# A change to a kernel

A Trainium2 kernel in raw Bass. Each change is traced through the code before it is run; then its result is given, and at the end why.

## The inputs

From the reference program:

~~~python
D_MODEL = 2048
BATCH = 1
SEQ = 256
DEPTH = 1
N_MEM = 256
D_MIX = D_MODEL
GROUP_W = D_MIX // 4
GLA_HEADS = 4
GLA_DV = GROUP_W // GLA_HEADS
GLA_DK = GLA_DV // 2
GLA_QK = GLA_HEADS * GLA_DK
GLA_V = GLA_HEADS * GLA_DV
GLA_RANK = 16
GLA_GATE_NORM = 16.0
GLA_CHUNK = 64
FNET_GROUPS = 4
FNET_CH = GROUP_W // FNET_GROUPS
HY_W = GROUP_W
HY_ORDER = 2
HY_BANDS = 16
HY_EMB = 2 * HY_BANDS + 1
HY_FFN = 64
HY_DECAY_SLOW = -math.log(1e-2) / 1.5
HY_DECAY_FAST = -math.log(1e-2) / 0.3
SC_W = GROUP_W
SHORT_W = 3
IN_SPLITS = (GLA_QK, GLA_QK, GLA_V, GLA_V, 2 * GLA_RANK, GROUP_W, 3 * HY_W, 3 * SC_W)
D_IN = 2 * GLA_QK + 2 * GLA_V + 2 * GLA_RANK + GROUP_W + 3 * HY_W + 3 * SC_W
XA_HEADS = 4
XA_HD = D_MODEL // XA_HEADS
D_FF = ((8 * D_MODEL // 3 + 255) // 256) * 256
EPS = 1e-6
DEPTH_2 = 2
CHUNK = 64
Q_BLOCK = 128
N_A = DEPTH_2 // 2
N_B = DEPTH_2 - N_A
CONV_E = D_MODEL
CONV_WIDTH = 31
DIFF_HEADS = 8
DIFF_HEAD_DIM = 128
DIFF_V = DIFF_HEADS * 2 * DIFF_HEAD_DIM
def setup_inputs(seed=0):
    out = dict(first_inputs(seed))
    for name, value in second_inputs(seed + 1).items():
        if name != "x":
            out[name + "_2"] = value
    return out
def setup_inputs(seed=0):
    import zlib
    import numpy as np
    out = dict(_drawn_inputs(seed))
    spreads = {}
    factors = {'gla_gk_b': 4.565,
     'gla_norm_g': 8.0,
     'hy_ffn_b1': 8.0,
     'hy_ffn_b2': 7.66,
     'hy_sin_freq': 8.0,
     'grp_norm_g': 3.203,
     'mem_norm_g': 8.0,
     'a_norm_g_2': 4.831,
     'a_dw_b_2': 2.892,
     'a_ln_g_2': 6.014,
     'a_ln_b_2': 6.394,
     'kv_norm_g_2': 5.857,
     'k_norm_g_2': 8.0,
     'b_norm_g_2': 6.071,
     'b_q_norm_g_2': 8.0,
     'b_subln_g_2': 8.0}
    for name, (base, spread) in spreads.items():
        noise = np.random.default_rng([zlib.crc32(name.encode()), seed]).standard_normal(out[name].shape)
        drawn = base * np.exp(spread * noise) if base else spread * noise
        out[name] = __import__('jax').numpy.asarray(drawn.astype(out[name].dtype))
    for name, factor in factors.items():
        out[name] = (out[name] * factor).astype(out[name].dtype)
    return out
~~~

## The kernel

This version passes the check below. Parts that the changes do not touch are left out, as marked.

~~~python
import math
from collections import deque
import numpy as np
import concourse.bass as bass
from concourse import mybir
F32 = mybir.dt.float32
F32R = mybir.dt.float32r
U32 = mybir.dt.uint32
AF = mybir.ActivationFunctionType
AL = mybir.AluOpType
AX = mybir.AxisListType
P = 128
T = 256
D = 2048
# ... lines 15 to 17 left out
CW = 31
LAM_INIT = 0.8 - 0.6 * math.exp(-0.3)
# ... lines 20 to 28 left out
class Queue:
# ... lines 30 to 44 left out
    def dma(self, line, out, in_, *after):
        self.wait(*after)
        line[1] += 16
        self.todo.append(lambda e: e.dma_start(out, in_).then_inc(line[0], 16))
        return line[0], line[1]
# ... lines 50 to 60 left out
        self.ap, self.read = ap, None
def build_program(nc, I, C, out, upto=99, dbg=None):
    base = (nc.sbuf_base + 31) // 32 * 32
    def at(name, kb, shape, dt=F32):
        return nc.alloc_sbuf_tensor_at(name, [P] + shape, dt, offset=base + int(kb * KB))
# ... lines 66 to 69 left out
    pe, act, dve, pool, sp = (Queue(sem(f"s_{n}")) for n in ("pe", "act", "dve", "pool", "sp"))
    X = at("X", 0, [2, D])
    Ahi, Alo = at("Ahi", 16, [16, T], F32R), at("Alo", 32, [16, T], F32R)
    RAW = at("RAW", 48, [4, 2048])
    WHI, WLO = at("WHI", 80, [4, 1024], F32R), at("WLO", 96, [4, 1024], F32R)
    IDN = at("IDN", 112, [128])
    ONE = at("ONE", 112.5, [128])
# ... lines 77 to 80 left out
    AR = 122
    banks = [nc.alloc_psum_tensor(f"ps{i}", [P, 512], F32) for i in range(8)]
    gemm_banks = deque([(Bank(banks[0]), Bank(banks[1])), (Bank(banks[2]), Bank(banks[3]))])
    pa = deque([Bank(banks[4]), Bank(banks[5])])
    pb = deque([Bank(banks[6]), Bank(banks[7])])
    def take(ring):
        b = ring.popleft()
        ring.append(b)
        return b
    def copy_a(o, i, *after, scale=1.0, func=AF.Copy, bias=None, acc=None):
        kw = {} if bias is None else {"bias": bias}
        if acc is not None:
            kw["accum_out"] = acc
        return act(lambda e: e.activation(o, i, func, scale=scale, **kw), *after)
    def copy_v(o, i, *after):
        return dve(lambda e: e.tensor_copy(o, i), *after)
    def tt(o, a, b, op, *after, q=None):
        return (q or dve)(lambda e: e.tensor_tensor(o, a, b, op), *after)
    def ts(o, a, s1, op0, s2, op1, *after, q=None):
        if op1 is None:
            return (q or dve)(lambda e: e.tensor_scalar(o, a, s1, None, op0), *after)
        return (q or dve)(lambda e: e.tensor_scalar(o, a, s1, s2, op0, op1), *after)
    def stt(o, a, s, b, op0, op1, *after):
        return dve(lambda e: e.scalar_tensor_tensor(out=o, in0=a, scalar=s, in1=b, op0=op0, op1=op1), *after)
    def mm(o, l, r, start, stop, *after, signal=False):
        return pe(lambda e: e.matmul(o, l, r, start=start, stop=stop, skip_group_check=True), *after, signal=signal)
# ... lines 107 to 110 left out
    def line(name):
        return [sem(name), 0]
# ... lines 113 to 118 left out
    t_one = pool(lambda e: e.memset(ONE[:, :], 1.0))
# ... lines 120 to 135 left out
    t_msk = pool.dma(line("d_msk"), MSK[:, :], C["masks"])
    b = take(pa)
    t = tr(b.ap[:, 0:48], GRAW[0:48, 0, :], t_id, signal=True, n=48)
    b.read = t_gn = copy_v(GC[:, 0, 0:48], b.ap[:, 0:48], t)
    t_late = {}
    def turn_gains():
        for g0 in (0, 3):
            b = take(pa)
            for g in range(g0, g0 + 3):
                t = tr(b.ap[:, (g - g0) * 128:(g - g0 + 1) * 128], GRAW[:, g, :], t_id, t_g, z0, b.read, signal=g == g0 + 2)
# ... lines 146 to 148 left out
            else:
                b.read = t_late["gc"] = copy_v(GC[:, 3:6, :], b.ap[:, 0:384].rearrange("p (g c) -> p g c", c=128), t)
    where = {name: (g, r) for name, _, _, g, r in GAINS}
    def gain(name, k=0):
        g, r = where[name]
        return GC[:, g, r + k:r + k + 1]
    def tap(j, kt):
        r = j * 16 + kt
        return GC[:, 2 + r // 128, r % 128:r % 128 + 1]
    chunks = []
    def plan(name, c0, w, r0=0, kt=16, n=1, order=None):
        W = I[name]
        W = W[0] if len(W.shape) == 3 else W
        for i in range(n):
            chunks.append((W, c0 + i * w, w, r0, kt, order or list(range(0, kt, 4 if w == 512 else 16))))
# ... lines 164 to 170 left out
    for a, b in ((0, 6), (6, 11)):
# ... lines 172 to 174 left out
        plan("w_down", 0, 512, r0=a * 512, kt=(b - a) * 4, n=4)
# ... lines 176 to 182 left out
    plan("b_w_out_2", 0, 512, n=4)
    pieces, halves = [], []
    for W, c0, w, r0, kt, order in chunks:
        per = 4 if w == 512 else 16
        for k in order:
            src = W[r0 + k * P:r0 + (k + per) * P, c0:c0 + w].rearrange("(k p) c -> p k c", p=P)
            ks = 2 if w == 512 else 16
            for h in range(per // ks):
                halves.append((len(pieces), h * ks * w, ks, w))
# ... lines 192 to 198 stand in the diff
            return
        state["dma"] += 1
        src, per, w = pieces[n]
        dst = RAW[:, n % 4, 0:per * w].rearrange("p (k c) -> p k c", c=w)
        landed[n] = sp.dma(lines[n % 4], dst, src, taken.get(n - 4))
    for _ in range(4):
        load_piece()
    def split_half():
        h = state["split"]
        if h >= len(halves):
            return
        state["split"] += 1
# ... lines 211 to 214 left out
        on_pool = state["pool"]
        lo_at[h] = tt(lo, raw, f(hi), AL.subtract, landed[n], hi_at[h], used.get(h - 4), q=pool if on_pool else dve)
# ... lines 217 to 219 left out
    bg = deque()
    def chunk(xT, ready, consume):
        _, _, w, _, kt, order = chunks[state["chunk"]]
        state["chunk"] += 1
        xhi, xlo = xT
        pair = take(gemm_banks)
        k = 0
        seq = [k0 + j for k0 in order for j in range(4 if w == 512 else 16)]
        while k < kt:
            while state["split"] <= min(state["half"] + 3, len(halves) - 1):
                split_half()
            h = state["half"]
            state["half"] += 1
            ks = halves[h][2]
            hi, lo = (s[:, h % 4, 0:ks * w].rearrange("p (k c) -> p k c", c=w) for s in (WHI, WLO))
            for j in range(ks):
                kk = seq[k + j]
                while kk not in ready:
                    bg.popleft()()
                for t in range(2):
                    o = pair[t].ap[:, 0:w]
                    s = slice(t * P, (t + 1) * P)
                    mm(o, xhi[:, kk, s], hi[:, j, :], k + j == 0, False, hi_at[h], lo_at[h], ready[kk],
                       pair[t].read if k + j == 0 else None)
                    mm(o, xhi[:, kk, s], lo[:, j, :], False, False)
# ... lines 245 to 251 stand in the diff
            b.read = None
        reads = consume([b.ap[:, 0:w] for b in pair], last)
        for b in pair:
            b.read = reads
        return last
    def drain():
        while bg:
            bg.popleft()()
    stat = [8]
    def cols(n):
        if stat[0] + n > 256:
            stat[0] = 8
        stat[0] += n
        return ST[:, stat[0] - n:stat[0]]
    def rstd(ss, width, after):
        n = ss.shape[-1]
        r = cols(n)
        t = ts(r, ss, 1.0 / width, AL.mult, EPS, AL.add, after, q=pool)
        return r, pool(lambda e: e.tensor_tensor(r, r, HALF[:, 0:n], AL.pow), t, t_half)
    def squares(src, junk, ready, free=None):
        ss = cols(2)
        toks = [copy_a(junk[:, t, :], src[:, t, :], ready, free, func=AF.Square, acc=ss[:, t:t + 1]) for t in range(2)]
        r, t = rstd(ss, D, toks)
        return r, t, toks
    def to_T(src, dst, kts, g, ready, free=None, tag=None):
        hi, lo = dst
        done = {}
        for k0 in range(kts[0], kts[1], 2):
            b = take(pa)
            for k in (k0, k0 + 1):
                for t in range(2):
                    o = (k - k0) * T + t * P
                    last = tr(b.ap[:, o:o + P], src(t, k), t_id, ready, b.read, signal=(k > k0 and t == 1))
            if g is None:
                o, i = hi[:, k0:k0 + 2, :], b.ap[:, :].rearrange("p (k c) -> p k c", c=T)
                th = copy_a(o, i, last, free)
                tl = tt(lo[:, k0:k0 + 2, :], i, f(o), AL.subtract, last, th, free)
                done[k0] = done[k0 + 1] = [th, tl]
            else:
                i = [b.ap[:, j * T:(j + 1) * T] for j in range(2)]
                th = [copy_a(hi[:, k0 + j, :], i[j], last, free, t_late.get("gc"), t_gn, scale=g(k0 + j)) for j in range(2)]
                for j in range(2):
                    k = k0 + j
                    done[k] = stt(lo[:, k, :], i[j], g(k), f(hi[:, k, :]), AL.mult, AL.subtract, last, th, free)
            b.read = [done[k0], done[k0 + 1]]
# ... lines 297 to 300 left out
    def add_x(i, xready, S=None):
        def consume(ps, t):
            c = slice(i * 512, (i + 1) * 512)
            r = [tt(X[:, h, c], ps[h], X[:, h, c], AL.add, t, xready) for h in range(2)]
            if S is None:
                return r
            if i == 0:
                S["ss"] = cols(8)
            q = [copy_a(ps[h], X[:, h, c], r[h], func=AF.Square, acc=S["ss"][:, 4 * h + i:4 * h + i + 1]) for h in range(2)]
            if "dst" in S:
                for k in (4 * i, 4 * i + 2):
                    bg.append(lambda k=k: S["T"].update(to_T(nat(X), S["dst"], (k, k + 2), S["gain"], r, S["free"])))
            if i == 3:
                ss = cols(2)
                a = dve(lambda e: e.tensor_reduce(ss, S["ss"].rearrange("p (h c) -> p h c", c=4), AX.X, AL.add), q)
# ... lines 316 to 319 left out
    l_dbg = line("d_dbg") if dbg else None
    def dump(name, ap, *after):
        if dbg and name in dbg:
            dumps.append(sp.dma(l_dbg, dbg[name], ap, *after))
# ... lines 324 to 329 left out
    IDF = at("IDF", AR + 44, [4, T])
    CC = at("CC", AR + 48, [2, 128])
    ALT = at("ALT", AR + 49, [2, 128])
    HX = at("HX", AR + 50, [2, 2, 512])
    U = at("U", AR + 58, [2, 512])
    UP = at("UP", AR + 62, [2, 512])
    UN = at("UN", AR + 66, [2, 512])
    CWB = at("CWB", AR + 70, [3, 512])
    Y = at("Y", AR + 76, [4, 512])
    hT = to_T(nat(X), A, (0, 16), lambda k: gain("norm", k), t_x)
# ... lines 340 to 345 stand in the diff
    W1 = at("W1", AR + 50, [64])
    W2 = at("W2", AR + 50.25, [64])
    FT = at("FT", AR + 50.5, [T])
    S1 = at("S1", AR + 51.5, [T])
    S2 = at("S2", AR + 52.5, [T])
    S3 = at("S3", AR + 53.5, [T])
    W3 = at("W3", AR + 26, [2048])
    DEC = at("DEC", AR + 58, [1024])
    WIN = at("WIN", AR + 62, [1024])
    HF = at("HF", AR + 66, [2, 1024])
    ED = at("ED", AR + 74, [2, 1024])
    t_f = pool.dma(l_f, W1[0:33, :], I["hy_ffn_w1"][0])
    t_f = pool.dma(l_f, W2[0:64, :], I["hy_ffn_w2"][0])
    t_f = pool.dma(l_f, FT[0:33, :], C["feats"])
    t_w3 = pool.dma(line("d_hw3"), W3[0:64, :], I["hy_ffn_w3"][0])
# ... lines 361 to 364 left out
    f_state = {}
    def sine(ps, bias, o, after):
        a = ts(o, ps, bias, AL.add, HFQ, AL.mult, after, t_gc)
        k = ts(S3[0:64, :], o, 1.0 / (2 * math.pi), AL.mult, MAGIC, AL.add, a)
        k = ts(S3[0:64, :], S3[0:64, :], -MAGIC, AL.add, None, None, k)
        for c in (C1, C2, C3):
            a = stt(o, S3[0:64, :], -c, o, AL.mult, AL.add, k, a)
        a = ts(o, o, 3.1415925, AL.min, -3.1415925, AL.max, a)
        return copy_a(o, o, a, func=AF.Sin)
    def filt1():
        b = take(pa)
        t = mm(b.ap[0:64, 0:T], W1[0:33, :], FT[0:33, :], True, True, t_f, b.read, signal=True)
        f_state["h1"] = b.read = sine(b.ap[0:64, 0:T], HB1, S1[0:64, :], t)
    def filt2():
# ... lines 379 to 385 stand in the diff
            dec = I["hy_decay"].flatten()[o * 1024:(o + 1) * 1024].partition_broadcast(P)
            td = pool.dma(l_dec, DEC[:, :], dec, free, t_gc)
            ta = copy_a(DEC[:, :], DEC[:, :], td, func=AF.Abs)
            sk = pool.dma(l_sk, TMP[0:1, 0:512], I["hy_skip"][0, o:o + 1, :], f_state.get("skip"))
            tf = []
            for t in range(2):
                tw = copy_a(WIN[:, :], DEC[:, :], ta, tf, t_c, free, func=AF.Exp, scale=ALT[:, t, 64:65])
                for half in range(2):
                    b = take(pa)
                    tm = mm(b.ap[:, :], S2[0:64, t * P:(t + 1) * P],
                            W3[0:64, o * 1024 + half * 512:o * 1024 + (half + 1) * 512], True, True,
                            f_state["h2"], t_w3, b.read, signal=True)
                    b.read = tt(HF[:, t, half * 512:(half + 1) * 512], b.ap[:, :], WIN[:, half * 512:(half + 1) * 512],
# ... lines 399 to 402 left out
            for t in range(2):
                te.append(tt(ED[:, t, 0:512], HF[:, t, 0:512], HF[:, t, 512:1024], AL.add, tz, free))
                te.append(tt(ED[:, t, 512:1024], HF[:, t, 0:512], HF[:, t, 512:1024], AL.subtract, tz, free))
            ts_ = tt(ED[0:1, 0, 0:512], ED[0:1, 0, 0:512], TMP[0:1, 0:512], AL.add, te, sk)
            f_state["skip"] = ts_
            f_state["ed"] = te + [ts_]
            f_state["reads"] = []
        return go
    def filt4(o, j):
        def go():
            b = take(pa)
            for t in range(2):
# ... lines 415 to 419 left out
                if j == 2:
                    lhs = FD2[:, t, :]
                last = mm(b.ap[:, :], lhs, rhs, t == 0, t == 1, f_state["ed"], t_c, t_l, b.read, signal=t == 1)
            b.read = copy_a(HS[:, o, j, :], b.ap[:, :], last, mix_free)
            f_state["free"] = [last]
            f_state[o, j] = b.read
        return go
    FD2 = at("FD2", AR + 54.5, [2, 128])
    FD4 = at("FD4", AR + 55.5, [2, 128])
# ... lines 429 to 435 stand in the diff
    l_u, l_cw = line("d_u"), line("d_cw")
    m = {"conv": None, "edge": None}
    def shift(ready):
        e0 = dve(lambda e: e.memset(UP[0:1, 0, :], 0.0), m["conv"], m["filt"])
        e1 = dve(lambda e: e.memset(UN[:, 1, :], 0.0), m["conv"], m["filt"])
        pool.dma(l_u, UP[1:P, :, :], U[0:P - 1, :, :], ready, m["conv"], m["filt"])
        pool.dma(l_u, UP[0:1, 1, :], U[P - 1:P, 0, :])
        pool.dma(l_u, UN[0:P - 1, 0, :], U[1:P, 0, :], e1)
        pool.dma(l_u, UN[P - 1:P, 0, :], U[0:1, 1, :])
        return e0, pool.dma(l_u, UN[0:P - 1, 1, :], U[1:P, 1, :])
    def short(dst, edges, ready, w_ready):
# ... lines 447 to 449 left out
        a = tt(dst, U[:, :, :], wb(1), AL.mult, ready, w_ready)
        b = tt(UP[:, :, :], UP[:, :, :], wb(0), AL.mult, tu, w_ready, e0)
        c = tt(UN[:, :, :], UN[:, :, :], wb(2), AL.mult, tu, w_ready)
        a = tt(dst, dst, UP[:, :, :], AL.add, a, b)
        a = tt(dst, dst, UN[:, :, :], AL.add, a, c)
        m["conv"] = a
        return a
    def load_cw(src, c0):
        w = src[0, :, c0:c0 + 512].partition_broadcast(P)
        return pool.dma(l_cw, CWB[:, :, :], w, m["conv"], m["filt"])
    def mixslice(i):
        return MIX[:, :, i * 512:(i + 1) * 512]
    def hy_consume(i):
        def consume(ps, t):
            m["filt"] = m["filt"] or f_state["done"]
            dst = mixslice(2) if i == 0 else HX[:, i - 1, :, :]
            w_ready = load_cw(I["hy_conv_w"], i * 512)
            reads = [copy_a(U[:, h, :], ps[h], t, m["conv"], m["filt"], scale=r1[:, h:h + 1]) for h in range(2)]
            edges = shift(reads)
            def later():
                m["hy", i] = short(dst, edges, reads, w_ready)
            bg.extend([lambda: None, later])
# ... lines 472 to 474 left out
    def finish_filters():
        f_state["done"] = [f_state[1, 4], f_state["free"]]
    bg.append(finish_filters)
    def group_norm(buf, k, ready):
        ss = cols(2)
        toks = [copy_a(TMP[:, h * 512:(h + 1) * 512], buf[:, h, :], ready, m.get("tmp"), func=AF.Square, acc=ss[:, h:h + 1])
# ... lines 481 to 483 left out
        m["g", k] = [ts(buf[:, h, :], buf[:, h, :], r[:, h:h + 1], AL.mult, None, None, t, toks) for h in range(2)]
    def long_conv(src, o, gate, ready, key):
        s = {}
        def spectrum(a):
            def go():
                br, bi = (take(pa), take(pa)) if a == 0 else (take(pb), take(pb))
                for b, j in ((br, a), (bi, 2 + a)):
                    for t in range(2):
                        last = mm(b.ap[:, :], FD[:, t, j * 128:(j + 1) * 128], src[:, t, :], t == 0, t == 1, t_c,
# ... lines 493 to 508 left out
        def back(t):
# ... lines 510 to 543 left out
    def sc_h(ps, t):
# ... lines 545 to 547 left out
        def later():
# ... lines 549 to 557 left out
    def fnet(ps, t):
        r = [copy_a(FU[:, h, :], ps[h], t, m["h1"], scale=r1[:, h:h + 1]) for h in range(2)]
        def part(g):
            def go():
# ... lines 562 to 565 left out
                for s in range(2):
                    last = mm(b.ap[:, :], FU[:, s, g * 128:(g + 1) * 128], FC[:, s, :], s == 0, s == 1, r, t_c, b.read,
                              signal=s == 1)
# ... lines 569 to 585 left out
        bg.extend(part(g) for g in range(4))
# ... lines 587 to 606 left out
    def gla_qk(ps, t):
        drain()
        free = [m["conv"], m["scd"], m["h1"], m["g", 2], m["g", 3]]
# ... lines 610 to 615 left out
        def later():
            for i, dst in ((0, QT), (1, KT_)):
# ... lines 618 to 622 left out
                b.read = g_["qk", i] = copy_a(dst[:, :, :], b.ap[:, :].rearrange("p (a c) -> p a c", c=T), last, free,
                                              scale=0.125 if i == 0 else 1.0)
# ... lines 625 to 627 left out
    def gla_lr(ps, t):
        r = [ts(LR[:, h, :], ps[h], r1[:, h:h + 1], AL.mult, None, None, t, g_["free"]) for h in range(2)]
        def later():
            b = take(pa)
            for d in range(2):
                for s in range(2):
                    last = tr(b.ap[0:16, d * T + s * P:d * T + (s + 1) * P], LR[:, s, d * 16:(d + 1) * 16], r, b.read,
                              signal=(d == 1 and s == 1))
# ... lines 636 to 642 left out
    def gates(d):
# ... lines 644 to 649 left out
        for p_ in range(2):
            s = slice(p_ * T, (p_ + 1) * T)
            bias = gain("gkb", 2 * d + p_)
# ... lines 653 to 656 left out
        b.read = a
# ... lines 658 to 702 left out
        b.read = g_["kn", d] = copy_v(KN[d][:, :], b.ap[:, :], last, g_["free"])
        sc = SCF if d == 0 else SCB
        g_["z", d] = dve(lambda e: e.memset(sc[:, :], 0.0), g_["free"])
    def gla_scores(d):
# ... lines 707 to 709 left out
        for par in range(2):
            b = take(pa)
            r = slice(par * 64, par * 64 + 64)
            for h in (par, 2 + par):
                for c in range(4):
# ... lines 715 to 717 left out
                    last = mm(b.ap[o, n:n + 64], KS[d][r, src], QS[d][r, src], True, True, g_["qs", d], g_["ks", d], b.read,
                              signal=(h == 2 + par and c == 3))
            dst = ch(sc[:, par * T:(par + 1) * T])
            b.read = dve(lambda e, dst=dst, b=b: e.copy_predicated(dst, mask, ch(b.ap[:, 0:T])), last, g_["z", d], t_msk)
            g_["sc", d].append(b.read)
    def gla_states(d):
# ... lines 724 to 726 left out
        for par in range(2):
            for h in range(4):
                for i, c in enumerate(order):
                    if c % 2 == par:
                        r, o = slice(par * 64, par * 64 + 64), slice((h % 2) * 64, (h % 2) * 64 + 64)
                        n = (h // 2) * T + (i // 2) * P
                        last = mm(bs[par].ap[o, n:n + P], KN[d][r, (c // 2) * T + h * 64:(c // 2) * T + (h + 1) * 64],
                                  VV[r, c // 2, h * 128:(h + 1) * 128], True, True, g_["kn", d], g_["v"], bs[par].read,
                                  signal=(h == 3))
# ... lines 736 to 747 left out
    def gla_out(s):
        b = take(pb)
        groups = [[], []]
        for h in range(4):
            for c in (2 * s, 2 * s + 1):
                half = slice((c % 2) * 64, (c % 2) * 64 + 64)
# ... lines 754 to 764 left out
        for terms in groups:
            for i, (c, o, l, r) in enumerate(terms):
                last = mm(o, l, r, c not in begun, False, last if i == 0 else None, g_["sc", 0], g_["sc", 1], g_["qe", 0],
                          g_["qe", 1], [g_["S", d, p_] for d in range(2) for p_ in range(2)], b.read,
                          signal=(i == len(terms) - 1))
# ... lines 770 to 775 left out
        r, t3 = rstd(ss, 128, t2)
        rb = r.unsqueeze(2).to_broadcast([P, 4, 128])
        b.read = tt(sq.rearrange("p (h c) -> p h c", c=128), b.ap[:, :].rearrange("p (h c) -> p h c", c=128), rb,
                    AL.mult, t3, last)
# ... lines 780 to 785 left out
    if dbg:
        drain()
# ... lines 788 to 795 left out
    bg.extend(mix_T(k) for k in (0, 2, 4, 6))
# ... lines 797 to 816 left out
    bg.extend(mem_T(k) for k in range(0, 16, 2))
# ... lines 818 to 824 left out
    def nat_T(ps, t, dst, k0, rs, rt, free):
        r = [copy_a(NT[:, h, :], ps[h], t, a_.get("nt"), rt, scale=rs[:, h:h + 1]) for h in range(2)]
        def later():
# ... lines 828 to 844 left out
    bg.extend(x_T(k) for k in range(0, 16, 2))
    for i in range(4):
        chunk(B, memT, lambda ps, t, i=i: nat_T(ps, t, XK, 4 * i, a_["rm"], a_["rmt"], xk_free))
# ... lines 848 to 853 left out
    SC = 512 ** -0.5
# ... lines 855 to 857 left out
    def attend(h):
        s = {}
        def scores():
            b = take(pa)
            q = [a_["nt_out", 4 * h], a_["nt_out", 4 * h + 2]]
            for t in range(2):
                for j in range(4):
                    last = mm(b.ap[:, t * T:(t + 1) * T], QX[:, 4 * h + j, t * P:(t + 1) * P], XK[:, 4 * h + j, :],
                              j == 0, j == 3, q, [a_["xk", k] for k in range(0, 16, 2)], b.read,
                              signal=(t == 1 and j == 3))
            mx, sm = cols(2), cols(2)
            t1 = dve(lambda e: e.tensor_reduce(mx, b.ap[:, :].rearrange("p (t c) -> p t c", c=T), AX.X, AL.max), last)
            t2 = ts(mx, mx, -SC, AL.mult, None, None, t1)
            es = [copy_a(EX[:, t * T:(t + 1) * T], b.ap[:, t * T:(t + 1) * T], t2, last, a_.get("ex"), m_tmp, func=AF.Exp,
                         scale=SC, bias=mx[:, t:t + 1], acc=sm[:, t:t + 1]) for t in range(2)]
            b.read = es
            t3 = dve(lambda e: e.reciprocal(sm, sm), es)
# ... lines 875 to 884 left out
        def outp(q):
            def go():
                b = take(pb)
                for j in range(2):
                    jj = 2 * q + j
                    for mt in range(2):
                        last = mm(b.ap[:, j * T:(j + 1) * T], XV[:, mt, h * 512 + jj * P:h * 512 + (jj + 1) * P],
                                  PT[:, mt * T:(mt + 1) * T], mt == 0, mt == 1, s["pT"], a_["v"], b.read,
                                  signal=(j == 1 and mt == 1))
                k0 = 4 * h + 2 * q
# ... lines 895 to 910 left out
    if dbg:
        drain()
    dump("x2", X[:, :, :], x_ready)
# ... lines 914 to 917 left out
    t_fa = tt(FA[:, :], GC[:, 1, 56:72], GC[:, 0, 64:80], AL.mult, t_gc, q_done)
    s_ = {"down": xo_done, "ac": None, "gt": None}
    for a, b_ in ((0, 6), (6, 11)):
        ffT = {}
        for i in range(a, b_):
            def gate(ps, t):
                s_["g"] = [copy_a(GT[:, h, :], ps[h], t, s_["gt"], xo_done, S3_["rt"], func=AF.Silu,
                                  scale=S3_["r"][:, h:h + 1]) for h in range(2)]
                return s_["g"]
            def up(ps, t, i=i, a=a, ffT=ffT):
                r = [stt(AC[:, h, :], ps[h], S3_["r"][:, h:h + 1], GT[:, h, :], AL.mult, AL.mult, t, s_["g"], s_["ac"],
                         xo_done) for h in range(2)]
                s_["gt"] = r
                def later():
                    k0 = 4 * (i - a)
                    d = to_T(lambda t, k: AC[:, t, (k - k0) * P:(k - k0 + 1) * P], (Fhi, Flo), (k0, k0 + 4), None, r,
                             s_["down"])
                    ffT.update(d)
                    s_["ac"] = [d[k0], d[k0 + 2]]
                bg.append(later)
                return r
            gu_done = chunk(A, hT, gate)
            gu_done = chunk(A, hT, up)
        if a == 6:
            hT = {}
            S4_ = {"dst": A, "gain": lambda k: FA[:, k:k + 1], "free": [gu_done, t_fa], "T": hT}
        for i in range(4):
            s_["down"] = chunk((Fhi, Flo), ffT, add_x(i, x_ready, S4_ if a == 6 else None))
        x_ready = (dve.sem, dve.count)
    x_ready = S4_["rt"]
    dump("x3", X[:, :, :], x_ready)
    FG = at("FG", AR + 50, [D])
    t_fg = pool.dma(line("d_fg"), FG[:, :], I["final_norm_g"].partition_broadcast(P), s_["down"], s_["ac"], s_["gt"])
    while bg:
        bg.popleft()()
    xT3 = [hT[k] for k in range(16)]
    x1 = [stt(X[:, t, :], X[:, t, :], S4_["r"][:, t:t + 1], FG[:, :], AL.mult, AL.mult, x_ready, t_fg, xT3) for t in range(2)]
    ra, tra, n_ = squares(X, XF, x1)
    tra = tt(ra, ra, S4_["r"], AL.mult, tra)
    dump("x4", X[:, :, :], x1, n_)
    PAD = CW - 1
    YT = at("YT", AR, [16, T + PAD])
    CV = at("CV", AR + 18, [16, T])
    ZT = at("ZT", AR + 34, [16, T])
    TA, TB = at("TA", AR + 50, [2, 512]), at("TB", AR + 54, [2, 512])
    MU, RS = at("MU", AR + 58, [T]), at("RS", AR + 59, [T])
    SQ = at("SQ", AR + 60, [4, T])
    Chi, Clo = at("Chi", AR, [16, T], F32R), at("Clo", AR + 64, [16, T], F32R)
    c_ = {"tb": x1, "cv": {}, "ta": x1, "acc": {}}
    zpad = dve(lambda e: e.memset(YT[:, :, 0:PAD], 0.0), s_["down"])
# ... lines 968 to 979 stand in the diff
            for q in range(2):
                b = take(pa)
                for k in range(2):
                    for s in range(2):
                        last = tr(b.ap[:, k * T + s * P:k * T + (s + 1) * P], TB[:, s, (2 * q + k) * P:(2 * q + k + 1) * P],
                                  r, b.read, signal=(k == 1 and s == 1))
                t = copy_a(dst[:, k0 + 2 * q:k0 + 2 * q + 2, off:off + T], b.ap[:, :].rearrange("p (k c) -> p k c", c=T),
                           last, free)
                b.read = c_[key, k0 + 2 * q] = c_[key, k0 + 2 * q + 1] = t
            c_["tb"] = last
        return later
    for i in range(4):
        def ca(ps, t):
            c_["a"] = [copy_a(TA[:, h, :], ps[h], t, c_["ta"], tra, scale=ra[:, h:h + 1]) for h in range(2)]
            return c_["a"]
        def cb(ps, t, i=i):
            r = [copy_a(TB[:, h, :], ps[h], t, c_["tb"], func=AF.Sigmoid, scale=ra[:, h:h + 1]) for h in range(2)]
# ... lines 997 to 1004 stand in the diff
    def zc(i):
        def consume(ps, t):
            r = [copy_a(TB[:, h, :], ps[h], t, c_["tb"], func=AF.Silu, scale=ra[:, h:h + 1]) for h in range(2)]
            bg.appendleft(nat_T2(ZT, 4 * i, r, "z", 0, s_["down"]))
            return r
        return consume
    def mean(kt):
        if kt == 0:
            c_["mb"] = take(pb)
        b = c_["mb"]
        last = mm(b.ap[:, 0:T], ONE[:, :], CV[:, kt, :], kt == 0, kt == 15, c_["acc", kt], t_one, b.read if kt == 0 else None,
                  signal=kt == 15)
        if kt == 15:
            b.read = c_["mu"] = ts(MU[:, :], b.ap[:, 0:T], 1.0 / D, AL.mult, None, None, last, n_)
    SQS = [SQ[:, 0:2, :], SQ[:, 2:4, :]]
    def centre(q):
        def go():
            k = slice(2 * q, 2 * q + 2)
            c_["xc", q] = tt(CV[:, k, :], CV[:, k, :], MU[:, :].unsqueeze(1).to_broadcast([P, 2, T]), AL.subtract, c_["mu"])
            c_["sqd", q] = copy_a(SQS[q % 2], CV[:, k, :], c_["xc", q], c_.get(("sq", q - 2)), func=AF.Square)
        return go
    def spread(q):
        def go():
            if q == 0:
                c_["vb"] = take(pb)
            for j in range(2):
                last = mm(c_["vb"].ap[:, 0:T], ONE[:, :], SQS[q % 2][:, j, :], q == 0 and j == 0, q == 7 and j == 1,
                          c_["sqd", q], c_["vb"].read if q == 0 else None, signal=j == 1)
            c_["sq", q] = last
            if q == 7:
                v = ts(MU[:, :], c_["vb"].ap[:, 0:T], 1.0 / D, AL.mult, EPS, AL.add, last, [c_["xc", j] for j in range(8)])
                c_["vb"].read = v
                t = copy_a(RS[:, :], MU[:, :], v, n_, func=AF.Sqrt)
                y = dve(lambda e: e.reciprocal(RS[:, :], RS[:, :]), t)
                t = tt(SQ[:, 0, :], RS[:, :], RS[:, :], AL.mult, y, c_["sq", 6], last)
                t = tt(SQ[:, 0, :], SQ[:, 0, :], MU[:, :], AL.mult, t)
                t = ts(SQ[:, 0, :], SQ[:, 0, :], -0.5, AL.mult, 1.5, AL.add, t)
                c_["rs"] = tt(RS[:, :], RS[:, :], SQ[:, 0, :], AL.mult, t)
        return go
    def scale_act(q):
        def go():
            k = slice(2 * q, 2 * q + 2)
            t = tt(CV[:, k, :], CV[:, k, :], RS[:, :].unsqueeze(1).to_broadcast([P, 2, T]), AL.mult, c_["rs"],
                   c_["sqd", q])
            for kt in (2 * q, 2 * q + 1):
                c_["s", kt] = copy_a(CV[:, kt, :], CV[:, kt, :], t, func=AF.Silu, scale=gain("lng", kt), bias=gain("lnb", kt))
        return go
    yT = {}
    def finish(k):
        def go():
            s = slice(k, k + 2)
            w = tt(CV[:, s, :], CV[:, s, :], ZT[:, s, :], AL.mult, c_["s", k], c_["s", k + 1], c_["z", k])
            th = copy_a(Chi[:, s, :], CV[:, s, :], w, [c_["acc", kt] for kt in range(16)])
            yT[k] = yT[k + 1] = tt(Clo[:, s, :], CV[:, s, :], f(Chi[:, s, :]), AL.subtract, w, th, n_)
        return go
    for kt in range(12):
        bg_mean = lambda kt=kt: mean(kt)
        bg.append(bg_mean)
    state["rate"] = 1
    bg.extend([lambda: mean(12), lambda: mean(13), lambda: mean(14), lambda: mean(15)])
# ... lines 1065 to 1069 left out
    bg.extend(scale_act(q) for q in range(8))
    for i in range(4):
        if i == 2:
            state["rate"] = 2
        z_done = chunk(A, hT, zc(i))
    state["rate"] = 1
    state["pool"] = False
    bg.extend(finish(k) for k in range(0, 16, 2))
    kvT = {}
    S5_ = {"dst": A, "gain": lambda k: gain("kvn", k), "free": z_done, "T": kvT}
    for i in range(4):
        co_done = chunk((Chi, Clo), yT, add_x(i, [x1, n_], S5_))
    x_ready = S5_["rt"]
    rd, trd = S5_["r"], S5_["rt"]
    if dbg:
        drain()
    dump("x5", X[:, :, :], x_ready)
    XD = at("XD", AR + 64, [2, D])
    Dhi, Dlo = at("Dhi", AR, [16, T], F32R), at("Dlo", AR + 16, [16, T], F32R)
# ... lines 1089 to 1114 stand in the diff
            for h in range(2):
                q = copy_a(ND[:, h, :], ps[h], t, d_["nd"], trd, func=AF.Square, scale=rd[:, h:h + 1])
                o = ss[:, 4 * h:4 * h + 4]
                sq.append(dve(lambda e, h=h, o=o: e.tensor_reduce(o, ND[:, h, :].rearrange("p (g c) -> p g c", c=128),
                                                               AX.X, AL.add), q))
            r, tr_ = rstd(ss, 128, sq)
            for h in range(2):
                o = r[:, 4 * h:4 * h + 4]
                tr_ = ts(o, o, rd[:, h:h + 1], AL.mult, None, None, tr_)
                rb = r[:, 4 * h:4 * h + 4].unsqueeze(2).to_broadcast([P, 4, 128])
                mult.append(tt(ND[:, h, :].rearrange("p (g c) -> p g c", c=128), ps[h].rearrange("p (g c) -> p g c", c=128),
                               rb, AL.mult, tr_, sq, t))
            def later():
                for q in range(2):
                    b = take(pa)
                    for k in range(2):
                        for s in range(2):
                            last = tr(b.ap[:, k * T + s * P:k * T + (s + 1) * P],
                                      ND[:, s, (2 * q + k) * P:(2 * q + k + 1) * P], mult, b.read,
                                      signal=(k == 1 and s == 1))
                    b.read = d_[key, k0 // 2 + q] = ts(dst[:, k0 + 2 * q:k0 + 2 * q + 2, :],
# ... lines 1136 to 1142 stand in the diff
        chunk(A, kvT, head_T(DKT, 4 * i, "kn", 1.0, [last_s, co_done], "k"))
    for i in range(4):
        def dv(ps, t, i=i):
            d_["v"] = [copy_a(DV[:, h, i * 512:(i + 1) * 512], ps[h], t, last_s, co_done, scale=rd[:, h:h + 1])
# ... lines 1147 to 1155 stand in the diff
    def diff(h, t):
        nk = P * (t + 1)
        s = {}
        def scores():
            b = take(pa)
            for mp in range(2):
                last = mm(b.ap[:, mp * nk:(mp + 1) * nk], DQT[:, 2 * h + mp, t * P:(t + 1) * P], DKT[:, 2 * h + mp, 0:nk],
                          True, True, d_["q", h], d_["k", h], b.read, signal=mp == 1)
            v = b.ap[:, 0:2 * nk].rearrange("p (m c) -> p m c", m=2)
            e = SM[:, 0:2 * nk].rearrange("p (m c) -> p m c", m=2)
            mask = MSK[:, 128:256].unsqueeze(1).to_broadcast([P, 2, P])
            t0 = [tt(e[:, :, nk - P:nk], v[:, :, nk - P:nk], mask, AL.add, last, d_["sm"], t_msk)]
            if t == 1:
                t0.append(copy_v(e[:, :, 0:P], v[:, :, 0:P], last, d_["sm"]))
            b.read = t0
            mx, sm = cols(2), cols(2)
            t1 = dve(lambda en: en.tensor_reduce(mx, e, AX.X, AL.max), t0)
            t2 = ts(mx, mx, -1.0, AL.mult, None, None, t1)
# ... lines 1174 to 1180 stand in the diff
        def turn():
            b = take(pa)
            for c in range(t + 1):
                last = tr(b.ap[:, c * P:(c + 1) * P], PD[:, c * P:(c + 1) * P], s["p"], b.read, signal=c == t)
            d_["pd"] = last
            b.read = s["pT"] = copy_a(PDT[:, 0:nk], b.ap[:, 0:nk], last, d_["pdt"])
        def outp():
            b = take(pb)
            for c in range(t + 1):
                last = mm(b.ap[:, 0:T], PDT[:, c * P:(c + 1) * P], DV[:, c, h * T:(h + 1) * T], c == 0, c == t, s["pT"],
                          d_["v"], b.read, signal=c == t)
            d_["pdt"] = last
            ss = cols(1)
            o = XD[:, t, h * T:(h + 1) * T]
            q = copy_a(o, b.ap[:, 0:T], last, xd_free, func=AF.Square, acc=ss)
            r, t2 = rstd(ss, T, q)
            b.read = d_["o", h, t] = ts(o, b.ap[:, 0:T], r[:, 0:1], AL.mult, None, None, t2, q)
        return scores, turn, outp
    sg = cols(2)
    t_sg = ts(sg, GC[:, 1, 47:49], 1.0 - LAM_INIT, AL.mult, None, None, t_gc)
    Ohi, Olo = at("Ohi", AR + 32, [16, T], F32R), at("Olo", 16, [16, T], F32R)
    oT = {}
    def gated(h):
        def go():
            s = slice(h * T, (h + 1) * T)
            g = [tt(XD[:, t, s], XD[:, t, s], DZ[:, t, s], AL.mult, d_["o", h, t], d_["z", h // 2][t]) for t in range(2)]
            d_["g", h] = g
        return go
    def out_T(h):
        def go():
# ... lines 1211 to 1222 stand in the diff
                                 scale=rd[:, h:h + 1]) for h in range(2)]
            for h in (2 * i, 2 * i + 1):
                bg.extend([gated(h), out_T(h)])
            return d_["z", i]
        dz_done = chunk((Dhi, Dlo), bT, dz)
    l_out = line("d_out")
    for i in range(4):
        def fin(ps, t, i=i):
            s = slice(i * 512, (i + 1) * 512)
            r = []
            for h in range(2):
                r.append(tt(X[:, h, s], ps[h], X[:, h, s], AL.add, t, x_ready))
                d_["out"] = sp.dma(l_out, out[0, h * P:(h + 1) * P, s], X[:, h, s], r[h])
            return r
        chunk((Ohi, Olo), oT, fin)
    sp.wait(d_["out"])
# ... lines 1239 to 1294 left out
def kernel(**inputs):
# ... lines 1296 to 1300 left out
    arrays, I, C = {}, {}, {}
    for name in _INS:
        a = _np.ascontiguousarray(inputs[name])
        arrays[f"in_{name}"] = a
        I[name] = nc.dram_tensor(f"in_{name}", a.shape, _mybir.dt.from_np(a.dtype), kind="ExternalInput").ap()
    for name, a in constants().items():
        arrays[f"c_{name}"] = a
        C[name] = nc.dram_tensor(f"c_{name}", a.shape, _mybir.dt.from_np(a.dtype), kind="ExternalInput").ap()
# ... lines 1309 to 1312 left out
~~~

## The check

Each version is built for the chip and then run in the instruction-level simulator with its race detector on. The run must end, and the outputs must be finite and agree with the reference within bounds. A version can fail by a data race, a semaphore race, a deadlock, NaN or inf, wrong values, a read of memory that it has not written, or a refusal by the build. The simulator fills memory that was never written with NaN and refuses most reads of bytes that still belong to an earlier tile.

## Change 1, to the kernel above

~~~diff
--- before.py
+++ after.py
@@ -192,7 +192,7 @@
             pieces.append((src, per, w))
     lines = [line(f"d_w{i}") for i in range(4)]
     landed, taken, hi_at, lo_at, used = {}, {}, {}, {}, {}
-    state = {"dma": 0, "split": 0, "half": 0, "chunk": 0, "pool": False, "rate": 1}
+    state = {"dma": 0, "split": 0, "half": 0, "chunk": 0, "pool": False, "rate": 1, "due": 0}
     def load_piece():
         n = state["dma"]
         if n >= len(pieces):
@@ -245,7 +245,9 @@
                     last = mm(o, xlo[:, kk, s], hi[:, j, :], False, k + j == kt - 1, signal=(j == ks - 1 and t == 1))
             used[h] = last
             k += ks
-            for _ in range(state["rate"]):
+            state["due"] += state["rate"]
+            while state["due"] >= 1:
+                state["due"] -= 1
                 if bg:
                     bg.popleft()()
         for b in pair:
@@ -340,6 +342,18 @@
     r1, tr1, mix_free = squares(X, MIX, t_x)
     turn_gains()
     t_gc = t_late["gc"]
+    LP, LAM = at("LP", AR + 60, [4, 128]), at("LAM", AR + 84.5, [8])
+    lam = cols(4)
+    t = pool.dma(line("d_lp"), LP[0:1, :, :], I["b_lambda_2"])
+    t = tt(LP[0:1, 0:4:2, :], LP[0:1, 0:4:2, :], LP[0:1, 1:4:2, :], AL.mult, t)
+    t_lp = t = dve(lambda e: e.tensor_reduce(lam[0:1, 0:2], LP[0:1, 0:4:2, :], AX.X, AL.add), t)
+    t = copy_a(lam[0:1, 0:2], lam[0:1, 0:2], t, func=AF.Exp)
+    t = tt(lam[0:1, 2:3], lam[0:1, 0:1], lam[0:1, 1:2], AL.subtract, t)
+    t_lam1 = ts(lam[0:1, 3:4], lam[0:1, 2:3], LAM_INIT, AL.add, None, None, t)
+    def spread_lambda():
+        b = take(pa)
+        t = mm(b.ap[:, 0:1], ONE[0:1, :], lam[0:1, 3:4], True, True, t_lam1, t_one, b.read, signal=True)
+        b.read = t_late["lam"] = ts(LAM[:, 0:1], b.ap[:, 0:1], -1.0, AL.mult, None, None, t)
     for o, c in ((FD, "fd"), (FC, "fc"), (IDF, "idf"), (CC, "cc"), (ALT, "alt")):
         t_c = pool.dma(l_c, o[:, :, :], C[c])
     l_f, l_dec, l_sk = line("d_f"), line("d_dec"), line("d_sk")
@@ -379,7 +393,7 @@
         b = take(pa)
         t = mm(b.ap[0:64, 0:T], W2[0:64, :], S1[0:64, :], True, True, f_state["h1"], b.read, signal=True)
         f_state["h2"] = b.read = sine(b.ap[0:64, 0:T], HB2, S2[0:64, :], t)
-        f_state["free"] = [t_gc]
+        f_state["free"] = [t_gc, t_lp]
     def filt3(o):
         def go():
             free = f_state["free"]
@@ -429,7 +443,7 @@
     l_fd = line("d_fd")
     pool.dma(l_fd, FD2[:, :, :], C["fd2"])
     t_l = pool.dma(l_fd, FD4[:, :, :], C["fd4"])
-    bg.extend([filt1, lambda: None, filt2, lambda: None])
+    bg.extend([filt1, lambda: None, spread_lambda, filt2, lambda: None, lambda: None])
     for o in range(2):
         bg.extend([filt3(o), lambda: None])
         bg.extend(filt4(o, j) for j in range(5))
@@ -968,12 +982,14 @@
     state["pool"] = True
     def conv(kt, j0, j1):
         def go():
-            if j0 == 0:
-                c_["acc", kt] = ts(CV[:, kt, :], YT[:, kt, 0:T], tap(0, kt), AL.mult, gain("dwb", kt), AL.add,
-                                   c_["y", kt], zpad, t_gc, s_["down"])
-            for j in range(max(j0, 1), j1):
-                c_["acc", kt] = stt(CV[:, kt, :], YT[:, kt, j:j + T], tap(j, kt), CV[:, kt, :], AL.mult, AL.add,
-                                    c_["acc", kt])
+            for j in range(j0, j1):
+                for k in (kt, kt + 1):
+                    if j == 0:
+                        c_["acc", k] = copy_a(CV[:, k, :], YT[:, k, 0:T], c_["y", k], zpad, t_gc, s_["down"],
+                                              func=AF.Identity, scale=tap(0, k), bias=gain("dwb", k))
+                    else:
+                        c_["acc", k] = stt(CV[:, k, :], YT[:, k, j:j + T], tap(j, k), CV[:, k, :], AL.mult, AL.add,
+                                           c_["acc", k])
         return go
     def nat_T2(dst, k0, r, key, off, free):
         def later():
@@ -997,8 +1013,8 @@
             y = [tt(TB[:, h, :], TB[:, h, :], TA[:, h, :], AL.mult, r[h], c_["a"]) for h in range(2)]
             c_["ta"] = y
             bg.appendleft(nat_T2(YT, 4 * i, y, "y", PAD, s_["down"]))
-            for kt in range(4 * i, 4 * i + 4):
-                bg.extend([conv(kt, 0, 8), conv(kt, 8, 16), conv(kt, 16, 24), conv(kt, 24, CW)])
+            for kt in (4 * i, 4 * i + 2):
+                bg.extend(conv(kt, j, min(j + 4, CW)) for j in range(0, CW, 4))
             return r
         chunk(A, hT, ca)
         chunk(A, hT, cb)
@@ -1089,26 +1105,12 @@
     DKT, DV = at("DKT", AR + 32, [16, T]), at("DV", AR + 48, [2, D])
     ND = at("ND", AR + 80, [2, 512])
     DQT, DZ = at("DQT", 16, [16, T]), at("DZ", 32, [2, D])
-    LP = at("LP", AR + 80, [4, 128])
     last_s = [c_["s", kt] for kt in range(16)] + [c_["tb"]]
     bT = {}
     bg.extend((lambda k=k: bT.update(to_T(nat(X), (Dhi, Dlo), (k, k + 2), lambda k: gain("bn", k), x_ready, co_done)))
               for k in range(0, 16, 2))
     d_ = {"nd": co_done}
-    l_lp = line("d_lp")
-    t = pool.dma(l_lp, LP[0:1, :, :], I["b_lambda_2"], last_s, co_done)
-    t = tt(LP[0:1, 0:4:2, :], LP[0:1, 0:4:2, :], LP[0:1, 1:4:2, :], AL.mult, t)
-    lam = cols(4)
-    t = dve(lambda e: e.tensor_reduce(lam[0:1, 0:2], LP[0:1, 0:4:2, :], AX.X, AL.add), t)
-    d_["nd"] = t
-    t = copy_a(lam[0:1, 0:2], lam[0:1, 0:2], t, func=AF.Exp)
-    t = tt(lam[0:1, 2:3], lam[0:1, 0:1], lam[0:1, 1:2], AL.subtract, t)
-    t = ts(lam[0:1, 3:4], lam[0:1, 2:3], LAM_INIT, AL.add, None, None, t)
-    b = take(pa)
-    t = mm(b.ap[:, 0:1], ONE[0:1, :], lam[0:1, 3:4], True, True, t, b.read, signal=True)
-    LAM = at("LAM", AR + 84, [8])
-    b.read = t_lam = ts(LAM[:, 0:1], b.ap[:, 0:1], -1.0, AL.mult, None, None, t)
-    def head_T(dst, k0, gname, scale, free, key):
+    def head_T(dst, k0, gname, scale, free, key, then=None):
         def consume(ps, t):
             sq, mult = [], []
             ss = cols(8)
@@ -1136,7 +1138,11 @@
                                                        b.ap[:, :].rearrange("p (k c) -> p k c", c=T), gain(gname),
                                                        AL.mult, scale, AL.mult, last, free)
                 d_["nd"] = last
-            bg.append(later)
+            while len(bg) < 2:
+                bg.append(lambda: None)
+            bg.insert(2, later)
+            if then:
+                then()
             return mult
         return consume
     for i in range(4):
@@ -1147,9 +1153,6 @@
                        for h in range(2)]
             return d_["v"]
         dkv_done = chunk(A, kvT, dv)
-    for i in range(4):
-        chunk((Dhi, Dlo), bT, head_T(DQT, 4 * i, "qn", 128 ** -0.5, dkv_done, "q"))
-    drain()
     SM, PD, PDT = TMP[:, 0:512], TMP[:, 512:768], TMP[:, 768:1024]
     d_["sm"] = d_["pd"] = d_["pdt"] = [a_["ex"], a_["pt"]]
     xd_free = co_done
@@ -1174,7 +1177,7 @@
             es = [copy_a(e[:, mp, :], e[:, mp, :], t2, func=AF.Exp, bias=mx[:, mp:mp + 1], acc=sm[:, mp:mp + 1])
                   for mp in range(2)]
             t3 = dve(lambda en: en.reciprocal(sm, sm), es)
-            t4 = tt(sm[:, 1:2], sm[:, 1:2], LAM[:, 0:1], AL.mult, t3, t_lam)
+            t4 = tt(sm[:, 1:2], sm[:, 1:2], LAM[:, 0:1], AL.mult, t3, t_late["lam"])
             p1 = ts(e[:, 1, :], e[:, 1, :], sm[:, 1:2], AL.mult, None, None, t4)
             s["p"] = stt(PD[:, 0:nk], e[:, 0, :], sm[:, 0:1], e[:, 1, :], AL.mult, AL.add, p1, d_["pd"])
             d_["sm"] = s["p"]
@@ -1211,12 +1214,17 @@
             oT.update(to_T(nat(XD), (Ohi, Olo), (2 * h, 2 * h + 2), lambda k: sg[:, k % 2:k % 2 + 1], [d_["g", h], t_sg],
                            d_["o", h, 1]))
         return go
-    jobs = [diff(h, t) for h in range(8) for t in range(2)]
-    for i in range(len(jobs) + 2):
-        for back, stage in ((2, 2), (1, 1), (0, 0)):
-            if 0 <= i - back < len(jobs):
-                bg.append(jobs[i - back][stage])
-    state["rate"] = 2
+    def attend2(i):
+        jobs = [diff(h, t) for h in (2 * i, 2 * i + 1) for t in range(2)]
+        for n in range(len(jobs) + 2):
+            for back in (2, 1, 0):
+                if 0 <= n - back < len(jobs):
+                    bg.append(jobs[n - back][back])
+            if n in (0, len(jobs)):
+                bg.append(lambda: None)
+    for i in range(4):
+        chunk((Dhi, Dlo), bT, head_T(DQT, 4 * i, "qn", 128 ** -0.5, dkv_done, "q", lambda i=i: attend2(i)))
+        state["rate"] = 1.5
     for i in range(4):
         def dz(ps, t, i=i):
             d_["z", i] = [copy_a(DZ[:, h, i * 512:(i + 1) * 512], ps[h], t, dkv_done, func=AF.Silu,
~~~

### Trace

1. Hunks in order.
 - `state` gains `"due"`, and the pop loop in `chunk` becomes a fractional counter.
 - The lambda chain moves up: LP at AR+60, LAM at AR+84.5, `lam = cols(4)`, line `d_lp`, and `spread_lambda` with one bank of `pa`.
 - `f_state["free"]` gains `t_lp`.
 - The early `bg` list grows from 4 to 6 entries.
 - `conv` works on pairs of kt, and tap 0 moves from DVE to ACT.
 - The conv queue is re-cut into eight pieces per pair.
 - The late lambda block goes.
 - `head_T` inserts `later` at index 2 and calls `then`.
 - The q loop moves below `diff` with `attend2`, its `drain()` goes, and the rate becomes 1.5.
 - `t_lam` becomes `t_late["lam"]`.

2. The counter. With rate 1, `due` goes 0, 1, 0: one pop per half. Rate 2 gives two pops. Rate 1.5 alternates one and two, exact in floating point. A 512-wide chunk with kt 16 has ks = 2, so 8 halves: 8 pops at rate 1, 12 at rate 1.5.

3. LP bytes. `[4, 128]` fp32 is 2 KiB, AR+60 to AR+62. DEC (AR+58 to 62) and U (AR+58 to 62) share them. Could the DEC load land while LP is still read? `td = pool.dma(l_dec, DEC[:, :], dec, free, t_gc)` takes `free`, now `[t_gc, t_lp]`. `t_lp` is the reduce, the last reader of LP, and it waits for the multiply. U is written only behind `m["filt"]`, after the filters. On this side the new list entry orders it.

4. LP before its load. `pool.dma(line("d_lp"), LP[0:1, :, :], ...)` carries no wait of its own. It stands in the Pool queue behind the `rstd` of `squares`, which waits for the ACT squares. GRAW is still read by `turn_gains` on PE, and GRAW's address is in left-out lines, so an overlap there can be neither shown nor excluded. The printed tiles at AR+58 to 62 are all written later.

5. LAM. It is 32 bytes at AR+84.5, that is 206.53 KiB above base, half a KiB above its old place. It must now survive from the mixer to the last block. Printed late tiles end at AR+84 (Y, ND) or AR+80 (Clo, XD). The left-out attention and FFN tiles cannot be checked.

6. `spread_lambda`. It waits `t_lam1`, `t_one` and `b.read`; the DVE read waits the signalled matmul and sets `b.read`. Partition 0 of ONE against partition 0 of `lam` gives K = 1, M = 128, N = 1: legal, into PSUM. `t_late["lam"]` is looked up only inside `scores`, long after that entry has been popped.

7. Two more entries ahead of the filters. `hy_consume` reads `f_state["done"]`, set by `finish_filters`. The list was 4 + 14 + 1 = 19 entries and is now 21. Can the first `hy_consume` come too early? The chunk order and rates there are left out. With whole 8-pop chunks, a count that covered 19 is at least 24, which covers 21; with one narrow chunk of one pop added, 25. No printed line shows a failure.

8. Columns of ST. `lam` takes four early columns. Visible sums are about 120 used through S5, 64 for the kn heads, 2 for `sg`, 64 for q and 96 for `diff`, so the ring wraps to 8 and ends near column 100. Would that overwrite `rd`, the last pair allocated in S5, near column 118? The total is the old one, and `rd` sits four columns higher than before, so the margin grows. `sg` stays near 184.

9. `conv`, first trip: kt = 0, pieces (0,4), (4,8), up to (28,31). Piece 0, j = 0: ACT Identity with per-partition scale and bias for k = 0 and 1, waiting `c_["y", k]`, `zpad`, `t_gc`, `s_["down"]`. j = 1: the DVE `stt` waits `c_["acc", k]`, the ACT token, which already covers YT and the pad. Later taps wait the previous DVE token for the same k. The last piece covers 28, 29, 30, so all 31 taps run once. Per i there are 2 × 8 = 16 entries, as 4 × 4 before. `nat_T2` is put at the left of `bg`, so `c_["y", 4i+3]` exists before kt = 4i+2. `mean` comes after every conv entry and sees the final token.

10. Moving the first CV write to ACT: could some DVE access to these bytes lose its order? `s_["down"]` is the last FFN matmul, which needed every Flo write, hence the gated products and their readers. That wait stayed on the new instruction. Identity is a cheap function, which the Trainium skill's ScalarE page says appears in every table set; scale and bias may be [128,1] operands.

11. Removed block. It waited `last_s, co_done` before LP, and gave `d_["nd"]`. ND's first write now waits `co_done`, the last matmul over Chi and Clo, which needed all `finish` results and so all of `c_["s"]`. LP no longer shares ND's bytes. DKT and DV still list `last_s`.

12. `head_T` order. `later` sits third in `bg`, and the next chunk pops 8 or 12, so `d_["nd"]` is renewed before the next `consume`. The q chunks also pop until `kk in ready`.

13. q with `attend2`. After q chunk 0, `bg` is two stubs, `later`, then 14 entries: 17. Chunk 1 pops 12, leaving 5; then 1 + 14 make 20. Chunk 2 leaves 8, then 23. Chunk 3 leaves 11, then 26. `d_["q", h]` has keys 2i and 2i+1, set by a `later` ahead of the scores for those heads. For job n, the turn of n−1 is queued before scores n, so `d_["pd"]` and `d_["sm"]` are current. Groups do not overlap. Each scores, turn and outp sets its bank's `read` within the same call.

14. Overlaid tiles. DQT lies on Ahi and waits `dkv_done`. XD lies on Clo and waits `co_done`. Olo slots 2h and 2h+1 lie on DQT's, and Ohi's on DKT's, both freed by `d_["o", h, 1]`, behind both scores of h. DQT for other heads uses other slots. `gated(h)` is appended in the dz chunks, after every `attend2` entry, so `d_["o", h, t]` exists in FIFO order. The `fin` chunks pop until `oT` is ready, so the missing `drain()` leaves nothing unissued.

15. Weighing. No printed line breaks an order, a bound or an operand rule. The riskiest access is the LP load at AR+60 under DEC, closed by `f_state["free"] = [t_gc, t_lp]`; what remains is its relation to GRAW and LAM's long life in left-out tiles. The forecast is a pass.

Verdict before the run: it passes the check (chance of passing: 80 in 100).

### Result

The version passed the check.

## Why change 1 passed

A near version read memory that it had not written, or went out of bounds:

~~~text
RuntimeError: Attempt to read data for sbuf tensor LP_149 (id: 106) accessed memory that's uninitialized
~~~

From that version to this one:

~~~diff
--- before.py
+++ after.py
@@ -1106,5 +1106,4 @@
     ND = at("ND", AR + 80, [2, 512])
     DQT, DZ = at("DQT", 16, [16, T]), at("DZ", 32, [2, D])
-    LP = at("LP", AR + 80, [4, 128])
     last_s = [c_["s", kt] for kt in range(16)] + [c_["tb"]]
     bT = {}
@@ -1140,5 +1139,7 @@
                                                        AL.mult, scale, AL.mult, last, free)
                 d_["nd"] = last
-            bg.extend([lambda: None, lambda: None, later])
+            while len(bg) < 2:
+                bg.append(lambda: None)
+            bg.insert(2, later)
             if then:
                 then()
~~~

The easiest place to break was the Python name `LP`, not its bytes. The loading DMA and the multiply receive slices of `LP` when they are called, but the reduce is `dve(lambda e: e.tensor_reduce(lam[0:1, 0:2], LP[0:1, 0:4:2, :], AX.X, AL.add), t)`. Its body looks `LP` up when the queued lambda runs; the printed `self.todo.append(lambda e: ...)` in `dma` shows that queued work is kept for later.

The near version still held `LP = at("LP", AR + 80, [4, 128])` further down. That line rebinds the same local, so the early reduce would read the second tensor, while the load and the multiply had used the one at AR+60. Nothing writes that second tensor before the reduce, which fits `sbuf tensor LP_149 ... accessed memory that's uninitialized`. The message gives no instruction, so the reduce is the likely reader.

Deleting the line leaves one binding, `LP, LAM = at("LP", AR + 60, [4, 128]), ...`, and all three accesses name the same bytes. The rule comes from the code, as Python closure binding; the message confirms it. The old kernel had a single `LP`, bound just before its use, so nothing rebound it. The DEC overlap is ordered separately by `f_state["free"] = [t_gc, t_lp]`.

On a chip. No chip run of this version is shown, and a pass in the simulator leaves that open.

The trace in hindsight. The forecast was right, but the trace did not reach the risk that the near version shows. Step 15 calls "the LP load at AR+60 under DEC" the riskiest access; the demonstrated one is the reduce's late lookup of `LP`. Step 11 lists the removed waits and says "LP no longer shares ND's bytes", which is true, but does not ask which tensor the deferred lambda names. Two details are off, and neither changes the forecast. In step 5, 206.53 KiB is where LAM ends; AR+84.5 puts its start at 206.5 KiB. In step 8, "`sg` stays near 184" holds for the new order only: the diff moves the q chunks, with their 64 columns, from before `sg = cols(2)` to after it. Recounted: 14 `attend2` entries, queue lengths 17, 20, 23 and 26, 21 early entries, and 12 pops at rate 1.5 all hold. Steps 4, 5, 7 and 8 rest on left-out lines or estimates; the pass settles the GRAW and LAM doubts of steps 4 and 5 for the checker only.

To carry over. When a block moves earlier in a builder that queues lambdas for later, list the names each lambda looks up when it runs, and check that no later assignment in the same function rebinds one of them.
